# A change to a kernel

A Trainium2 kernel in Tile. Each change is traced through the code before it is run; then its result is given, and at the end why.

## The inputs

From the reference program:

~~~python
D_MODEL = 1024
BATCH = 1
SEQ = 512
DEPTH = 1
PLE_DIM = 256
MLA_HEADS = 8
MLA_NOPE_DIM = 64
MLA_ROPE_DIM = 32
MLA_V_DIM = 64
Q_LORA_RANK = 384
KV_LORA_RANK = 256
SB_HEADS = 8
SB_HEAD_DIM = 64
MLA_WIDTH = MLA_HEADS * MLA_V_DIM
SB_WIDTH = SB_HEADS * SB_HEAD_DIM
MIX_WIDTH = MLA_WIDTH + SB_WIDTH
IN_SPLITS = (Q_LORA_RANK,
             Q_LORA_RANK + KV_LORA_RANK,
             Q_LORA_RANK + KV_LORA_RANK + MLA_ROPE_DIM,
             Q_LORA_RANK + KV_LORA_RANK + MLA_ROPE_DIM + SB_WIDTH,
             Q_LORA_RANK + KV_LORA_RANK + MLA_ROPE_DIM + 2 * SB_WIDTH)
IN_COLS = Q_LORA_RANK + KV_LORA_RANK + MLA_ROPE_DIM + 3 * SB_WIDTH
ROPE_THETA = 10000.0
Q_BLOCK = 128
N_EXPERTS = 32
TOP_K = 4
D_FF = 1024
SWIGLU_LIMIT = 7.0
SWIGLU_ALPHA = 1.702
EXPERT_BLOCK = 128
RMS_EPS = 1e-6
MAX_POS_OFFSET = 4096
kernel_name = "hybrid_mla_stickbreak_moe_ple"
_drawn_inputs = setup_inputs
def setup_inputs(seed: int = 0) -> dict:
    key = jax.random.key(seed)
    ks = jax.random.split(key, 24)
    def nrm(k, shape, scale):
        return jax.random.normal(k, shape, jnp.float32) * scale
    def gain(k, shape):
        return 1.0 + 0.05 * jax.random.normal(k, shape, jnp.float32)
    offsets = jax.random.randint(ks[2], (BATCH, 1), 0, MAX_POS_OFFSET, dtype=jnp.int32)
    positions = offsets + jnp.arange(SEQ, dtype=jnp.int32)[None, :]
    return {
        'x': nrm(ks[0], (BATCH, SEQ, D_MODEL), 1.0),
        'p': nrm(ks[1], (DEPTH, BATCH, SEQ, PLE_DIM), 1.0),
        'positions': positions,
        'w_in': nrm(ks[3], (DEPTH, D_MODEL, IN_COLS), D_MODEL ** -0.5),
        'g_attn': gain(ks[4], (DEPTH, D_MODEL)),
        'g_cq': gain(ks[5], (DEPTH, Q_LORA_RANK)),
        'w_uq': nrm(ks[6], (DEPTH, Q_LORA_RANK, MLA_HEADS * (MLA_NOPE_DIM + MLA_ROPE_DIM)), Q_LORA_RANK ** -0.5),
        'g_ckv': gain(ks[7], (DEPTH, KV_LORA_RANK)),
        'w_ukv': nrm(ks[8], (DEPTH, KV_LORA_RANK, MLA_HEADS * (MLA_NOPE_DIM + MLA_V_DIM)), KV_LORA_RANK ** -0.5),
        'g_out_mla': gain(ks[9], (DEPTH, MLA_WIDTH)),
        'g_out_sb': gain(ks[10], (DEPTH, SB_WIDTH)),
        'w_o': nrm(ks[11], (DEPTH, MIX_WIDTH, D_MODEL), MIX_WIDTH ** -0.5),
        'g_moe': gain(ks[12], (DEPTH, D_MODEL)),
        'w_router': nrm(ks[13], (DEPTH, D_MODEL, N_EXPERTS), D_MODEL ** -0.5),
        'b_router': nrm(ks[14], (DEPTH, N_EXPERTS), 0.01),
        'w_gu': nrm(ks[15], (DEPTH, N_EXPERTS, D_MODEL, 2 * D_FF), D_MODEL ** -0.5),
        'b_gu': nrm(ks[16], (DEPTH, N_EXPERTS, 2 * D_FF), 0.01),
        'w_dn': nrm(ks[17], (DEPTH, N_EXPERTS, D_FF, D_MODEL), D_FF ** -0.5),
        'b_dn': nrm(ks[18], (DEPTH, N_EXPERTS, D_MODEL), 0.01),
        'g_ple': gain(ks[19], (DEPTH, D_MODEL)),
        'w_ple_gate': nrm(ks[20], (DEPTH, D_MODEL, D_MODEL), D_MODEL ** -0.5),
        'w_ple_proj': nrm(ks[21], (DEPTH, PLE_DIM, D_MODEL), PLE_DIM ** -0.5),
        'g_final': gain(ks[22], (D_MODEL,)),
    }
def setup_inputs(seed=0):
    import zlib
    import numpy as np
    out = dict(_drawn_inputs(seed))
    spreads = {}
    factors = {'b_router': 2.859, 'b_gu': 8.0, 'b_dn': 8.0, 'g_ple': 8.0}
    for name, (base, spread) in spreads.items():
        noise = np.random.default_rng([zlib.crc32(name.encode()), seed]).standard_normal(out[name].shape)
        drawn = base * np.exp(spread * noise) if base else spread * noise
        out[name] = __import__('jax').numpy.asarray(drawn.astype(out[name].dtype))
    for name, factor in factors.items():
        out[name] = (out[name] * factor).astype(out[name].dtype)
    return out
~~~

## The kernel

This version passes the check below. Parts that the changes do not touch are left out, as marked.

~~~python
import math
from contextlib import ExitStack
import concourse.bass as bass
import concourse.tile as tile
from concourse import mybir
from concourse.bass import ds
from concourse._compat import with_exitstack
F32 = mybir.dt.float32
F16 = mybir.dt.float16
BF16 = mybir.dt.bfloat16
I32 = mybir.dt.int32
U32 = mybir.dt.uint32
AF = mybir.ActivationFunctionType
OP = mybir.AluOpType
AX = mybir.AxisListType
PSUM = bass.MemoryType.PSUM
P = 128
D = 1024
SEQ = 512
NT = SEQ // P
KD = D // P
NE = 32
TOPK = 4
EPS = 1e-6
# ... lines 25 to 35 left out
def hybrid_layer(ctx: ExitStack, tc: tile.TileContext, x, p, positions, w_in, g_attn, g_cq, w_uq, g_ckv,
                 w_ukv, g_out_mla, g_out_sb, w_o, g_moe, w_router, b_router, w_gu, b_gu, w_dn, b_dn,
                 g_ple, w_ple_gate, w_ple_proj, g_final, out):
    nc = tc.nc
    V, A, G, PE, SY = nc.vector, nc.scalar, nc.gpsimd, nc.tensor, nc.sync
    def bc(ap, n):
        return ap.to_broadcast(n)
# ... lines 43 to 46 left out
    cst = ctx.enter_context(tc.tile_pool(name="cst", bufs=1))
    rawp = ctx.enter_context(tc.tile_pool(name="rawp", bufs=2))
    hlp = ctx.enter_context(tc.tile_pool(name="hlp", bufs=2))
    small = ctx.enter_context(tc.tile_pool(name="small", bufs=2))
    raw2 = ctx.enter_context(tc.tile_pool(name="raw2", bufs=2, reuse_waits="tile"))
    hl2 = ctx.enter_context(tc.tile_pool(name="hl2", bufs=1, reuse_waits="tile"))
    s8p = ctx.enter_context(tc.tile_pool(name="s8p", bufs=2, reuse_waits="tile"))
# ... lines 54 to 56 left out
    ap_ = att.enter_context(tc.tile_pool(name="att", bufs=1, reuse_waits="tile"))
    po = att.enter_context(tc.tile_pool(name="po", bufs=2, space=PSUM, reuse_waits="tile"))
    pz = att.enter_context(tc.tile_pool(name="pz", bufs=2, space=PSUM, reuse_waits="tile"))
    pm = att.enter_context(tc.tile_pool(name="pm", bufs=2, space=PSUM, reuse_waits="tile"))
    def tmp32():
        return ap_.tile([P, 512], F32, name="t32", tag="t32", bufs=6)
    def load(name, ap, kk, n, eng=None, pool=None):
        r = (pool or rawp).tile([P, 4096], F32, name="raw", tag="raw")
        v = r[:, :kk * n].rearrange("p (k n) -> p k n", k=kk)
        if ap is not None:
            (eng or SY).dma_start(v, ap)
        return v
    def split_pieces(v, n):
        t = hlp.tile([P, 2, 4096], F16, name="whl", tag="raw")
        hv, lv = (t[:, q].rearrange("p (k n) -> p k n", k=v.shape[1]) for q in range(2))
        w = v.shape[2] // n
        for m in range(n):
            q = slice(m * w, (m + 1) * w)
# ... lines 75 to 80 stand in the diff
        hv, lv = (t[:, q, :kk * n].rearrange("p (k n) -> p k n", k=kk) for q in range(2))
        if scales is None:
            for k in range(0, kk, -(-kk // 2)):
                q = slice(k, min(kk, k + -(-kk // 2)))
                A.activation(hv[:, q], v[:, q], AF.Copy, scale=SW)
                V.scalar_tensor_tensor(lv[:, q], v[:, q], SW, hv[:, q], op0=OP.mult, op1=OP.subtract)
        else:
            for k in range(kk):
                A.activation(hv[:, k], v[:, k], AF.Copy, scale=scales[:, k:k + 1])
                V.scalar_tensor_tensor(lv[:, k], v[:, k], scales[:, k:k + 1], hv[:, k], op0=OP.mult,
                                       op1=OP.subtract)
        return hv, lv
    def kview(ap):
        return ap.rearrange("(k p) f -> p k f", p=P)
    acc = cst.tile([P, NT, D], F32, name="acc")
    xv = x.rearrange("(i p) d -> p i d", p=P)
    for i in range(NT):
        SY.dma_start(acc[:, i], xv[:, i])
    wiv = kview(w_in)
    r_qs = load("qs", None, KD, 512)
    for m in range(4):
        SY.dma_start(r_qs[:, :, m * P:(m + 1) * P], wiv[:, :, 672 + m * P:672 + (m + 1) * P])
    posi = ap_.tile([NT, 2 * P], I32, name="posi", tag="t16h", bufs=T16)[:, :P]
    A.dma_start(posi, positions[0].rearrange("(i p) -> i p", p=P))
    t_ = tmp32()
    rows, jp, posr = t_[:48, :P], t_[:, P:2 * P], t_[:NT, 2 * P:3 * P]
    r0 = 0
    gcol = {}
    for name, g in (("attn", g_attn), ("cq", g_cq), ("ckv", g_ckv), ("om", g_out_mla), ("os", g_out_sb),
                    ("moe", g_moe), ("ple", g_ple)):
        n = g.shape[1] // P
        A.dma_start(rows[r0:r0 + n], g[0].rearrange("(k p) -> k p", p=P))
        gcol[name] = (r0, n)
        r0 += n
    G.iota(jp, pattern=[[1, P]], base=0, channel_multiplier=-1, allow_small_or_imprecise_dtypes=True)
    identf = cst.tile([P, P], F32, name="identf")
    V.tensor_scalar(identf, jp, 0.0, None, op0=OP.is_equal)
    ident = cst.tile([P, P], F16, name="ident")
    V.tensor_copy(ident, identf)
    identb = ap_.tile([P, P], BF16, name="identb")
    V.tensor_copy(identb, identf)
    cmask = ap_.tile([P, P], BF16, name="cmask")
    V.tensor_scalar(cmask, jp, 0.0, NEG, op0=OP.is_gt, op1=OP.mult)
    smask = ap_.tile([P, P], BF16, name="smask")
    V.tensor_scalar(smask, jp, 0.0, NEG, op0=OP.is_le, op1=OP.mult)
# ... lines 126 to 131 left out
    before = cst.tile([P, P], F16, name="before")
    V.tensor_scalar(before, jp, 0.0, None, op0=OP.is_gt)
    slots = cst.tile([P, P], F16, name="slots")
    G.iota(slots, pattern=[[1, P]], base=-SHIFT, channel_multiplier=0, allow_small_or_imprecise_dtypes=True)
    slotf = cst.tile([P, P], F32, name="slotf")
    G.iota(slotf, pattern=[[1, P]], base=0, channel_multiplier=0, allow_small_or_imprecise_dtypes=True)
    pcol = cst.tile([P, 1], F32, name="pcol")
    G.iota(pcol, pattern=[[0, 1]], base=0, channel_multiplier=1, allow_small_or_imprecise_dtypes=True)
    mhalf = cst.tile([P, 8], F32, name="mhalf")
# ... lines 141 to 146 left out
    def rstd_of(ss, n, mul=1.0, name="rs"):
# ... lines 148 to 155 left out
        A.activation(hi, src, AF.Copy, scale=scale)
        V.scalar_tensor_tensor(lo, src, scale, hi, op0=OP.mult, op1=OP.subtract)
    def mm3(ps, ah, al, bh, bl, first, last):
        PE.matmul(ps, ah, bh, start=first, stop=False, skip_group_check=True)
        PE.matmul(ps, ah, bl, start=False, stop=False, skip_group_check=True)
        PE.matmul(ps, al, bh, start=False, stop=last, skip_group_check=True)
    def mmp(name="mm"):
        return pm.tile([P, 512], F32, name=name, tag="mm")
    def ptp():
        return mmp("tp")
# ... lines 166 to 169 left out
    gw = cst.tile([P, 48], F32, name="gw")
# ... lines 171 to 185 left out
    V.tensor_scalar(nrd, nrd, -MAGIC, None, op0=OP.add)
    c1 = 6.28125
    c2 = float(np.float32(np.floor((2 * math.pi - c1) * 2 ** 21) / 2 ** 21))
    c3 = 2 * math.pi - c1 - c2
    for c in (c1, c2, c3):
        V.scalar_tensor_tensor(ang, nrd, -c, ang, op0=OP.mult, op1=OP.add)
    V.tensor_scalar(ang, ang, math.pi, -math.pi, op0=OP.min, op1=OP.max)
    sin_t = ap_.tile([P, NT, 16], F32, name="sin_t")
    A.activation(sin_t, ang, AF.Sin)
    V.scalar_tensor_tensor(ang, ang, -1.0, ang, op0=OP.mult, op1=OP.max)
    V.tensor_scalar(ang, ang, -1.0, math.pi / 2, op0=OP.mult, op1=OP.add)
    cos_t = ap_.tile([P, NT, 16], F32, name="cos_t")
    sin_i = A.activation(cos_t, ang, AF.Sin)
    junk = cst.tile([P, D], BF16, name="junk")
    epsc = cst.tile([P, 1], F32, name="epsc")
    V.memset(epsc, EPS)
    xs2 = [s8p.tile([P, 2, D], F32, name="xs", tag="s8") for _ in range(2)]
    xs = [xs2[i // 2][:, i % 2] for i in range(NT)]
    for i in range(NT):
        ss = small.tile([P, 1], F32, name="ss", bufs=4)
        A.activation(junk, acc[:, i], AF.Square, accum_out=ss)
        sq_ = A.activation(ss, ss, AF.Sqrt, scale=1.0 / D, bias=epsc)
        r = small.tile([P, 1], F32, name="rx", bufs=4)
        V.reciprocal(r, ss)
        V.tensor_scalar(xs[i], acc[:, i], r, None, op0=OP.mult)
    pl_ = A.preload_act_table_set("natural_log_exp_and_others")
# ... lines 212 to 214 left out
    t_ = raw2.tile([P, 2, KD, SEQ], F16, name="uT", tag="raw")
    uTh, uTl = t_[:, 0], t_[:, 1]
    for k in range(KD):
        ps = mmp("xtp")
        for i in range(NT):
            PE.transpose(ps[:, i * P:(i + 1) * P], xs[i][:, k * P:(k + 1) * P], identf)
        hl(uTh[:, k], uTl[:, k], ps, gc("attn")[:, k:k + 1])
    sqh = s8p.tile([P, 8, SEQ], F16, name="sqh", tag="s8")
    sql = s8p.tile([P, 8, SEQ], F16, name="sql", tag="s8")
    def sb_unit(w, off, m, scale):
        ps = mmp()
        for k in range(KD):
            mm3(ps, w[0][:, k, m * P:(m + 1) * P], w[1][:, k, m * P:(m + 1) * P], uTh[:, k], uTl[:, k],
                k == 0, k == KD - 1)
        hl(sqh[:, off + m], sql[:, off + m], ps, scale / S)
    def tok_proj(ps, ah, al, w, c0, c1):
# ... lines 231 to 236 stand in the diff
    vsh, vsl, cqh, cql = t_[:, :4], t_[:, 4:8], t_[:, 8:11], t_[:, 11:14]
    def vs_unit(i, w):
        ps = mmp()
        tok_proj(ps, tk(uTh, i), tk(uTl, i), w, 0, 512)
        hl(vsh[:, i], vsl[:, i], ps, SX / S)
    ckh = ap_.tile([P, 2, SEQ], F16, name="ckh", tag="m2", bufs=2)
    ckl = ap_.tile([P, 2, SEQ], F16, name="ckl", tag="m2", bufs=2)
    kr = ap_.tile([P, NT, 32], F32, name="kr")
    cs3 = ap_.tile([P, 3, 384], F32, name="cs", tag="cs")
# ... lines 246 to 252 stand in the diff
        A.activation(cs[:, :n], ps[:, :n], AF.Copy, scale=1.0 / S)
        A.activation(junk[:, :n], ps[:, :n], AF.Square, scale=1.0 / S, accum_out=ss)
        r = rstd_of(ss, n)
        V.tensor_scalar(cs[:, :n], cs[:, :n], r, None, op0=OP.mult)
        if nr:
            V.tensor_scalar(kr[:, i], ps[:, n:n + nr], 1.0 / S, None, op0=OP.mult)
            rope(kr[:, i:i + 1], i, 1)
        def rest():
            tp = ptp()
# ... lines 262 to 268 stand in the diff
        t = small.tile([P, 2, 8, 16], F32, name="rt", tag="rt", bufs=1)
        x1, x2 = x12[:, :, :16], x12[:, :, 16:]
        t1, t2 = t[:, 0, :h], t[:, 1, :h]
        V.tensor_tensor(t1, x2, sb, op=OP.mult)
        V.tensor_tensor(t2, x1, sb, op=OP.mult)
        V.tensor_tensor(x1, x1, cb, op=OP.mult)
        V.tensor_tensor(x2, x2, cb, op=OP.mult)
        V.tensor_tensor(x1, x1, t1, op=OP.subtract)
        V.tensor_tensor(x2, x2, t2, op=OP.add)
    wrt = ap_.tile([P, KD, NE], F32, name="wrt")
    SY.dma_start(wrt, kview(w_router[0]))
    brt = ap_.tile([P, NE], F32, name="brt")
    SY.dma_start(brt, b_router.to_broadcast([P, NE]))
    rmoe = ap_.tile([P, NT], F32, name="rmoe")
# ... lines 283 to 285 left out
    btab = rm.tile([64, 2 * D], F16, name="btab")
    uhl = []
# ... lines 288 to 291 left out
    def router_w():
        V.tensor_scalar(erow, slotf[:96, :NE].rearrange("p (o e) -> p o e", o=1).to_broadcast([96, 3, NE]), -1.0, 31.0,
                        op0=OP.mult, op1=OP.add)
        V.tensor_scalar(erow[:, :, 0:1], erow[:, :, 0:1], 200000.0, None, op0=OP.add)
        V.tensor_scalar(erow[:, :, 1:2], erow[:, :, 1:2], 100000.0, None, op0=OP.add)
        t96 = tmp32()[:96, :96]
        V.tensor_tensor(t96, erow.rearrange("p a e -> p (a e)"), identf[:96, :96], op=OP.mult)
        V.tensor_reduce(ecol, t96, axis=AX.X, op=OP.add)
        V.memset(permbd, 0.0)
        V.tensor_tensor(st256, identf[:64, 0:2], identf[:64, 32:34], op=OP.add)
        V.tensor_scalar(st256, st256, SW, None, op0=OP.mult)
        V.tensor_tensor(wrt, wrt, gc("moe").rearrange("p (k o) -> p k o", o=1).to_broadcast([P, KD, NE]), op=OP.mult)
        V.tensor_scalar(brt, brt, SX, None, op0=OP.mult)
    def bias_l():
        later["bgr"] = load("bgu", None, 1, 2 * D)[:, 0]
        for q in range(2):
            SY.dma_start(later["bgr"][q * 32:(q + 1) * 32], b_gu)
    def bias_w():
        b = later["bgr"]
        for c in range(0, 2 * D, 512):
            t = ap_.tile([P, 512], F16, name="bth", tag="t16h", bufs=T16)[32:64]
# ... lines 313 to 318 stand in the diff
    kT = {}
    def head_transposes(t, th, tl):
        for g in range(2):
            ps = ptp()
            for h in range(4):
                PE.transpose(ps[:96, h * P:(h + 1) * P], t[:, g * 4 + h], identf)
            hl(th[:, g * 4:(g + 1) * 4], tl[:, g * 4:(g + 1) * 4],
               ps[:96].rearrange("p (h t) -> p h t", h=4), SX)
    def kv_unit(i):
        if i == 0:
            t_ = raw2.tile([P, 2, 8, SEQ], F16, name="kT", tag="raw")
            kT[0], kT[1] = t_[:, 0], t_[:, 1]
        t = ap_.tile([P, 8, 96], F32, name="kt", tag="qkt", bufs=2)
# ... lines 332 to 338 stand in the diff
            vl = vml[:, i, hg * 256:(hg + 1) * 256].rearrange("p (h c) -> p h c", h=4)
            hl(vh, vl, v[:, :, 64:], SX / S)
        later["k", i] = lambda: head_transposes(t, tk(kT[0][:96], i), tk(kT[1][:96], i))
    t_ = hl2.tile([P, 2, 8, SEQ], F16, name="qT", tag="raw")
    qT = [t_[:, 0], t_[:, 1]]
    def q_unit(i):
# ... lines 345 to 351 stand in the diff
        later["q", i] = lambda: head_transposes(t, tk(qT[0][:96], i), tk(qT[1][:96], i))
    def tmp16():
        return (ap_.tile([P, 512], F16, name="t16h", tag="t16h", bufs=T16),
                ap_.tile([P, 512], F16, name="t16l", tag="t16l", bufs=T16))
    def sb_stages(i, hs, o):
        w = len(hs) * (i + 1) * P
        q_ = slice(i * P, (i + 1) * P)
        st = {}
        def blk(t, n, j):
            c = (n * (i + 1) + j) * P
            return t[:, c:c + P]
        def scores():
            z = pz.tile([P, 512], F32, name="z", tag="z")
            first = True
            for n, h in enumerate(hs):
                pp = slice((h % 2) * 64, (h % 2) * 64 + 64)
                for j in range(i + 1):
                    k_ = slice(j * P, (j + 1) * P)
                    mm3(blk(z, n, j), sqh[pp, 4 + h // 2, k_], sql[pp, 4 + h // 2, k_], sqh[pp, h // 2, q_],
                        sql[pp, h // 2, q_], first, False)
                    first = False
                PE.matmul(blk(z, n, i), identb, smask, start=False, stop=True, skip_group_check=True)
            st["z"] = z
        def soft():
            t = tmp32()[:, :w]
            zz = st["z"][:, :w]
            A.activation(t, zz, AF.Abs)
            A.activation(t, t, AF.Exp, scale=-1.0)
            A.activation(t, t, AF.Ln, bias=1.0)
            V.scalar_tensor_tensor(t, zz, 0.0, t, op0=OP.max, op1=OP.add)
            sh, sl = tmp16()
            V.tensor_copy(sh[:, :w], t)
            V.tensor_tensor(sl[:, :w], t, sh[:, :w], op=OP.subtract)
            st["s"] = sh, sl
        def sums():
            for n in range(len(hs)):
                for j in range(i + 1):
                    for jj in range(j, i + 1):
                        for s_ in st["s"]:
                            PE.matmul(blk(st["z"], n, j), ntri if jj == j else nones, blk(s_, n, jj), start=False,
                                      stop=jj == i, skip_group_check=True)
        def probs():
            t = tmp32()[:, :w]
            A.activation(t, st["z"][:, :w], AF.Exp)
            ah, al = tmp16()
# ... lines 397 to 399 left out
        def pv():
            ah, al = st["a"]
# ... lines 402 to 407 left out
    def mla_stages(i, hs, o, rsum):
        n = (i + 1) * P
        w = len(hs) * n
        st = {}
        def scores():
            qh, ql = (tk(t_, i) for t_ in qT)
            ps = pz.tile([P, 512], F32, name="s", tag="s")
            for m, h in enumerate(hs):
                r = ps[:, m * n:(m + 1) * n]
                mm3(r, qh[:96, h], ql[:96, h], kT[0][:96, h, :n], kT[1][:96, h, :n], True, False)
                PE.matmul(r[:, n - P:], identb, cmask, start=False, stop=True, skip_group_check=True)
            st["s"] = ps
        def soft():
            ps = st["s"]
            mx = small.tile([P, 4], F32, name="mx", bufs=4)
# ... lines 423 to 425 left out
            pt = tmp32()
            for m, h in enumerate(hs):
                A.activation(pt[:, m * n:(m + 1) * n], ps[:, m * n:(m + 1) * n], AF.Exp, scale=sc,
                             bias=mx[:, m:m + 1], accum_out=rsum()[:, h:h + 1])
            st["p"] = pt
        def transposes():
            for c in range(0, w, P):
                PE.transpose(st["s"][:, c:c + P], st["p"][:, c:c + P], identf)
        def parts():
            st["h"] = tmp16()
            hl(st["h"][0][:, :w], st["h"][1][:, :w], st["s"][:, :w], 1024.0)
        def pv():
            ph, pl = st["h"]
            for m, h in enumerate(hs):
                for j in range(i + 1):
                    c = m * n + j * P
                    mm3(o()[:, h], ph[:, c:c + P], pl[:, c:c + P], vmh[:, j, h * 64:(h + 1) * 64],
                        vml[:, j, h * 64:(h + 1) * 64], j == 0, j == i)
        return scores, soft, transposes, parts, pv
    def units(i):
        g = {3: 1, 2: 1, 1: 2, 0: 4}[i]
        if g > 1:
            return [list(range(a + b, a + b + 2 * g, 2)) for b in range(0, 8, 2 * g) for a in range(2)]
        return [[h] for h in range(8)]
    mT = {}
# ... lines 451 to 459 stand in the diff
            acco[i, g] = po.tile([P, 8, 64], F32, name="o%d" % g, tag="o")
        return acco[i, g]
    def rsum_of(i):
        if i not in rs_t:
            rs_t[i] = small.tile([P, 8], F32, name="rsum", bufs=3)
        return rs_t[i]
    def group_out(i, g):
        ps = acco.pop((i, g))
        o = ap_.tile([P, 512], F32, name="o", tag="qkt", bufs=2)
        if g == 0:
            rsum = rs_t.pop(i)
            rr = small.tile([P, 8], F32, name="rr")
            V.tensor_scalar(rsum, rsum, 1024.0 * SX, None, op0=OP.mult)
            V.reciprocal(rr, rsum)
            V.tensor_tensor(o.rearrange("p (h d) -> p h d", h=8), ps,
                            rr.rearrange("p (h o) -> p h o", o=1).to_broadcast([P, 8, 64]), op=OP.mult)
        else:
            A.activation(o, ps.rearrange("p h d -> p (h d)"), AF.Copy, scale=1.0 / (1024.0 * SX))
        ss = small.tile([P, 1], F32, name="sso", bufs=4)
        A.activation(junk[:, :512], o, AF.Square, accum_out=ss)
        r = rstd_of(ss, 512)
        V.tensor_scalar(o, o, r, None, op0=OP.mult)
        def rest():
            if i not in mT:
                mT[i] = (ap_.tile([P, KD, P], F16, name="mTh", tag="m2", bufs=2),
                         ap_.tile([P, KD, P], F16, name="mTl", tag="m2", bufs=2))
            tp = ptp()
            for k in range(4):
                PE.transpose(tp[:, k * P:(k + 1) * P], o[:, k * P:(k + 1) * P], identf)
            hl(mT[i][0][:, g * 4:(g + 1) * 4], mT[i][1][:, g * 4:(g + 1) * 4],
               tp.rearrange("p (k t) -> p k t", k=4), SX)
# ... lines 491 to 521 stand in the diff
        i8 = small.tile([P, 8], U32, name="i8v")
        V.max(t8, lg)
        V.max_index(i8, t8, lg)
        idf = small.tile([P, 4], F32, name="idf")
        V.tensor_copy(idf, i8[:, :4])
        eq = small.tile([P, 4, 2 * NE], F32, name="eq", tag="rt", bufs=1)[:, :, :NE]
        V.tensor_tensor(eq, slotf[:, :NE].rearrange("p (o e) -> p o e", o=1).to_broadcast([P, 4, NE]),
                        idf.rearrange("p (k o) -> p k o", o=1).to_broadcast([P, 4, NE]), op=OP.is_equal)
        with nc.allow_low_precision(reason="zeros and one 1"):
            V.tensor_reduce(M16[:, i], eq.rearrange("p k e -> p e k"), axis=AX.X, op=OP.add)
        for ii in range(NT - 1, i - 1, -1):
            PE.matmul(ps[:, NE:2 * NE], before if ii == i else onesm, M16[:, ii], start=ii == NT - 1, stop=ii == i)
        V.scalar_tensor_tensor(posf[:, i], M16[:, i], -float(SHIFT), ps[:, NE:2 * NE], op0=OP.mult, op1=OP.add)
        def gates():
            nmx = small.tile([P, 1], F32, name="nmx")
            V.tensor_scalar(nmx, t8[:, 0:1], -1.0 / SX, None, op0=OP.mult)
            ex = small.tile([P, NE], F32, name="ex")
            A.activation(ex, lg, AF.Exp, scale=1.0 / SX, bias=nmx)
            V.tensor_tensor(ex, ex, M16[:, i], op=OP.mult)
            gs = small.tile([P, 1], F32, name="gs")
            V.tensor_reduce(gs, ex, axis=AX.X, op=OP.add)
            V.reciprocal(gs, gs)
            V.tensor_scalar(gs, gs, SX, None, op0=OP.mult)
            hl(X3[:, i, 0], X3[:, i, 1], ex, gs)
        return gates
    def u_parts(i, q):
        c = slice(q * 512, (q + 1) * 512)
# ... lines 549 to 571 stand in the diff
            gu, dn = w_gu[reg], w_dn[reg]
        else:
            gu = w_gu[ds(reg, 1)].rearrange("o d f -> (o d) f")
            dn = w_dn[ds(reg, 1)].rearrange("o d f -> (o d) f")
        gv, dv = kview(gu), kview(dn)
        r = []
        for q in (0, 2, 1, 3):
            r.append(lambda pool=None, q=q: load("gu", gv[:, :, q * 512:(q + 1) * 512], KD, 512, pool=pool))
        for q in range(2):
            r.append(lambda pool=None, q=q: load("dn", dv[:, q * 4:(q + 1) * 4], 4, D, pool=pool))
# ... lines 582 to 584 left out
    loaders["t"] = [lambda pool: load("pj", kview(w_ple_proj[0]), 2, D, pool=pool),
                    lambda pool: load("g0", wpv[:, :, :512], KD, 512, pool=pool),
                    lambda pool: load("g1", wpv[:, :, 512:], KD, 512, pool=pool)]
    def load_chunk(s_, q):
        if s_ not in loaders:
            reg = s_ if s_ < 2 else SY.value_load(order[0:1, s_:s_ + 1], min_val=0, max_val=NE - 1)
# ... lines 591 to 597 left out
    def issue(upto):
        nonlocal nld
        while nld < min(upto, len(jobs)) and (jobs[nld][0] in (0, 1) or "order" in later):
            raws[jobs[nld]] = load_chunk(*jobs[nld])
            nld += 1
    NATIVE = [c < 128 for c in CAPS]
    def advance(upto):
        nonlocal nsp, nhl
        while nsp <= min(upto, len(jobs) - 1):
            issue(nsp + RUN)
            j = jobs[nsp]
            if j[1] == 5 and NATIVE[j[0]]:
                parts[j] = None
            else:
                parts[j] = split(raws[j], pool=hlp if nhl % 3 else hl2)
                nhl += 1
            nsp += 1
# ... lines 615 to 620 stand in the diff
        sb_unit(w_qs, 0, m, 0.5)
    w_ks = split(r_ks)
    r_vs = load("vs", wiv[:, :, 1696:2208], KD, 512)
    for m in range(4):
        sb_unit(w_ks, 4, m, 0.25)
    w_vs = split(r_vs)
    r_cq = load("cq", wiv[:, :, 0:384], KD, 384)
    for i in range(NT):
# ... lines 629 to 636 stand in the diff
    def uq_w():
        wq["kv"] = split(later["r_ukv"], gc("ckv", gw))
# ... lines 639 to 724 stand in the diff
    ph_ = moe.enter_context(tc.tile_pool(name="ph", bufs=4, space=PSUM, reuse_waits="tile"))
    py_ = moe.enter_context(tc.tile_pool(name="py", bufs=2, space=PSUM, reuse_waits="tile"))
    pg_ = moe.enter_context(tc.tile_pool(name="pg", bufs=2, space=PSUM, reuse_waits="tile"))
    uh, ul = uhl
    issue(RUN)
    def pg(name="pg"):
        return pg_.tile([P, 512], F32, name=name, tag="pg")
    slots2 = mk.tile([P, P], F16, name="slots2")
    G.iota(slots2.rearrange("p (a s) -> p a s", a=2), pattern=[[0, 2], [1, 64]], base=-SHIFT, channel_multiplier=0,
# ... lines 734 to 741 left out
    def sort_rank():
        M3 = mk.tile([P, NT, 3, NE], F16, name="M3")
        V.tensor_copy(M3, M16.rearrange("p i (o e) -> p i o e", o=1).to_broadcast([P, NT, 3, NE]))
        cps = pg()
        for i in range(NT):
            PE.matmul(cps[:96, 0:NE], onesm[:, :96], M16[:, i], start=i == 0, stop=i == NT - 1)
        for i in range(NT):
            PE.matmul(cps[:96, NE:NE + 1], M3[:, i].rearrange("p a e -> p (a e)"), onesm[:, :1], start=i == 0,
                      stop=i == NT - 1)
        krow = mk.tile([96, NE], F32, name="krow")
        V.scalar_tensor_tensor(krow, cps[:96, :NE], 32.0, erow[:, 0], op0=OP.mult, op1=OP.add)
        kcol = mk.tile([96, 1], F32, name="kcol")
        V.scalar_tensor_tensor(kcol, cps[:96, NE:NE + 1], 32.0, ecol, op0=OP.mult, op1=OP.add)
# ... lines 755 to 758 left out
        V.tensor_scalar(gtm, krow, kcol, None, op0=OP.is_gt)
        V.tensor_reduce(rank, gtm, axis=AX.X, op=OP.add)
# ... lines 761 to 765 left out
    def sort_cols():
        xps = pg_.tile([P, 1024], F16, name="xps", tag="pg")
        for i in range(NT):
            PE.transpose(xps[:96, i * P:(i + 1) * P], X3[:, i].rearrange("p a e -> p (a e)"), ident)
# ... lines 770 to 800 left out
        V.tensor_scalar(nb, over, 0.0, None, op0=OP.is_gt)
# ... lines 802 to 807 left out
        V.tensor_tensor_scan(cb, nb, zr, 0.0, op0=OP.add, op1=OP.add)
        V.tensor_copy(tot, cb[0:1, NE - 1:NE])
        bpos = mk.tile([P, 1], F32, name="bpos")
        V.tensor_scalar(tb, cb, pcol, None, op0=OP.is_le)
        V.tensor_reduce(bpos, tb, axis=AX.X, op=OP.add)
# ... lines 813 to 815 left out
        V.tensor_tensor(fs, cb, nb, op=OP.subtract)
# ... lines 817 to 820 left out
        V.tensor_tensor(tb, boh, fs, op=OP.mult)
# ... lines 822 to 852 left out
    def gather(oh, gate, c, dup, parts=True):
# ... lines 854 to 858 left out
        for n in range(2 if parts else 1):
            us = (uhl[n],) if parts else uhl
# ... lines 861 to 869 left out
        ps = pg()
# ... lines 871 to 876 left out
        tp = pg_.tile([P, 1024], F16, name="ohT_ps", tag="pg")
# ... lines 878 to 911 left out
    def act_split(lv, c):
        t = mp.tile([P, 4, 2, P], F16, name="acts", bufs=2)
        w = c if c <= 64 else P
        ah, al = t[:, :, 0, :c], t[:, :, 1, :c]
        if c <= 64:
            t = t.rearrange("p m a c -> p m (a c)")
            ah, al = t[:, :, :c], t[:, :, c:2 * c]
        hl(ah, al, lv, SX / S)
        return (t[:, :, :2 * c] if c <= 64 else None), ah, al
    def down(y, act, raw, w, j, c, last):
        for m in range(4):
            for n in range(2):
                first, end = j == 0 and m == 0, last and m == 3
# ... lines 925 to 928 left out
                both, ah, al = act
# ... lines 930 to 943 left out
    def combine(group):
        for i in range(NT):
            for n in range(2):
                ps = pg()
                last = len(group) - 1
# ... lines 949 to 954 left out
    def overflow():
        nover = nc.values_load(tot[0:1, 0:1], min_val=0, max_val=MAXBLK)
        with tc.For_i(0, nover, 1) as b:
# ... lines 958 to 961 left out
            st = mp.tile([P, 1], F32, name="st")
# ... lines 963 to 992 left out
    for ns_, s_ in enumerate(RUNS):
# ... lines 994 to 1004 left out
        for j in range(2):
            w = take(s_, 4 + j)
            raw = raws.pop((s_, 4 + j))
# ... lines 1008 to 1022 left out
        return pt_.tile([P, 512], F32, name=name, tag="tp")
# ... lines 1024 to 1030 left out
        ps = tps_()
# ... lines 1032 to 1043 left out
    for i in range(NT):
        ss = small.tile([P, 1], F32, name="ss", bufs=4)
# ... lines 1046 to 1051 left out
        ps = tps_()
# ... lines 1053 to 1056 left out
    for i in range(NT):
# ... lines 1058 to 1064 left out
        ss = small.tile([P, 1], F32, name="ssf", bufs=4)
# ... lines 1066 to 1073 left out
def kernel(**inputs):
# ... lines 1075 to 1081 left out
    for name in _INS:
        a = _np.ascontiguousarray(inputs[name])
        arrays[f"in_{name}_dram"] = a
        args.append(nc.dram_tensor(f"in_{name}_dram", a.shape, _mybir.dt.from_np(a.dtype), kind="ExternalInput").ap())
    for i, (shape, dtype) in enumerate(_OUTS):
        dt = _mybir.dt.from_np(_np.dtype(dtype))
        args.append(nc.dram_tensor(f"out_{i}_dram", shape, dt, kind="ExternalOutput").ap())
# ... lines 1089 to 1093 left out
~~~

## The check

Each version is built for the chip and then run in the instruction-level simulator with its race detector on. The run must end, and the outputs must be finite and agree with the reference within bounds. A version can fail by a data race, a semaphore race, a deadlock, NaN or inf, wrong values, a read of memory that it has not written, or a refusal by the build. The simulator fills memory that was never written with NaN and refuses most reads of bytes that still belong to an earlier tile. Tile gives a tile its slot at its first write; tiles of one tag take their slots in the order in which the code first writes them, while other ready work may be reordered; a deadlock over slots is found when the kernel is built.

## Change 1, to the kernel above

~~~diff
--- before.py
+++ after.py
@@ -75,6 +75,15 @@
             A.activation(hv[:, :, q], v[:, :, q], AF.Copy, scale=SW)
             V.scalar_tensor_tensor(lv[:, :, q], v[:, :, q], SW, hv[:, :, q], op0=OP.mult, op1=OP.subtract)
         return hv, lv
+    def split_steps(v, scales, key):
+        kk, n = v.shape[1], v.shape[2]
+        t = hlp.tile([P, 2, 4096], F16, name="whl", tag="raw")
+        hv, lv = (t[:, q, :kk * n].rearrange("p (k n) -> p k n", k=kk) for q in range(2))
+        wq[key] = hv, lv
+        for k in range(kk):
+            A.activation(hv[:, k], v[:, k], AF.Copy, scale=scales[:, k:k + 1])
+            V.scalar_tensor_tensor(lv[:, k], v[:, k], scales[:, k:k + 1], hv[:, k], op0=OP.mult, op1=OP.subtract)
+            yield 0.6 * n
     def split(v, scales=None, pool=None):
         kk, n = v.shape[1], v.shape[2]
         t = (pool or hlp).tile([P, 2, 4096], F16, name="whl", tag="raw")
@@ -231,6 +240,11 @@
         kk = w[0].shape[1]
         for k in range(kk):
             mm3(ps, ah[:, k], al[:, k], w[0][:, k, c0:c1], w[1][:, k, c0:c1], k == 0, k == kk - 1)
+    def tok_steps(ps, ah, al, w, c0, c1):
+        kk = w[0].shape[1]
+        for k in range(kk):
+            mm3(ps, ah[:, k], al[:, k], w[0][:, k, c0:c1], w[1][:, k, c0:c1], k == 0, k == kk - 1)
+            yield 1.26 * (c1 - c0)
     def tk(t, i):
         return t[:, :, i * P:(i + 1) * P]
     t_ = raw2.tile([P, 16, 512], F16, name="vscq", tag="raw")
@@ -246,7 +260,7 @@
     ncs = [0]
     def c_unit(i, w, n, nr, th, tl):
         ps = mmp()
-        tok_proj(ps[:, :n + nr], tk(uTh, i), tk(uTl, i), w, 0, n + nr)
+        yield from tok_steps(ps[:, :n + nr], tk(uTh, i), tk(uTl, i), w, 0, n + nr)
         ss = small.tile([P, 1], F32, name="ssc", bufs=4)
         cs = cs3[:, ncs[0] % 3]
         ncs[0] += 1
@@ -262,7 +276,7 @@
             for k in range(n // P):
                 PE.transpose(tp[:, k * P:(k + 1) * P], cs[:, k * P:(k + 1) * P], identf)
             hl(tk(th, i), tk(tl, i), tp[:, :n].rearrange("p (k t) -> p k t", t=P), SX)
-        return rest
+        later[i, n] = rest
     def rope(x12, i, h):
         cb = cos_t[:, i:i + 1].to_broadcast([P, h, 16])
         sb = sin_t[:, i:i + 1].to_broadcast([P, h, 16])
@@ -313,6 +327,7 @@
             A.activation(btab[0:32, c:c + 512], b[0:32, c:c + 512], AF.Copy, scale=SX)
             A.activation(t, b[32:64, c:c + 512], AF.Copy, scale=SX)
             V.scalar_tensor_tensor(btab[32:64, c:c + 512], b[32:64, c:c + 512], SX, t, op0=OP.mult, op1=OP.subtract)
+            yield 300
     wq = {}
     vmh = ap_.tile([P, NT, 512], F16, name="vmh")
     vml = ap_.tile([P, NT, 512], F16, name="vml")
@@ -332,7 +347,7 @@
         V.tensor_copy(t[:, :, 64:], kr[:, i:i + 1].to_broadcast([P, 8, 32]))
         for hg in range(2):
             ps = mmp()
-            tok_proj(ps, tk(ckh, i), tk(ckl, i), wq["kv"], hg * 512, (hg + 1) * 512)
+            yield from tok_steps(ps, tk(ckh, i), tk(ckl, i), wq["kv"], hg * 512, (hg + 1) * 512)
             v = ps.rearrange("p (h c) -> p h c", h=4)
             A.activation(t[:, hg * 4:(hg + 1) * 4, :64], v[:, :, :64], AF.Copy, scale=1.0 / S)
             vh = vmh[:, i, hg * 256:(hg + 1) * 256].rearrange("p (h c) -> p h c", h=4)
@@ -345,7 +360,7 @@
         t = ap_.tile([P, 8, 96], F32, name="qt", tag="qkt", bufs=2)
         for hg in range(2):
             ps = mmp()
-            tok_proj(ps[:, :384], tk(cqh, i), tk(cql, i), wq["q"], hg * 384, (hg + 1) * 384)
+            yield from tok_steps(ps[:, :384], tk(cqh, i), tk(cql, i), wq["q"], hg * 384, (hg + 1) * 384)
             A.activation(t[:, hg * 4:(hg + 1) * 4], ps[:, :384].rearrange("p (h c) -> p h c", h=4), AF.Copy,
                          scale=1.0 / S)
         rope(t[:, :, 64:], i, 8)
@@ -451,9 +466,16 @@
     dense = []
     def fill(ns):
         while dense and ns > 0:
-            c, f = dense.pop(0)
-            f()
-            ns -= c
+            d = dense[0]
+            if callable(d):
+                dense.pop(0)
+                d()
+                ns -= 300
+                continue
+            try:
+                ns -= next(d)
+            except StopIteration:
+                dense.pop(0)
     acco, rs_t = {}, {}
     def acc_o(i, g):
         if (i, g) not in acco:
@@ -491,31 +513,40 @@
         return rest
     def wo_unit(i, n):
         ps = mmp()
-        tok_proj(ps, *mT[i], wq["o", n], 0, 512)
+        yield from tok_steps(ps, *mT[i], wq["o", n], 0, 512)
         V.scalar_tensor_tensor(acc[:, i, n * 512:(n + 1) * 512], ps, 1.0 / S, acc[:, i, n * 512:(n + 1) * 512],
                                op0=OP.mult, op1=OP.add)
-    def route_a(i):
-        ss = small.tile([P, 1], F32, name="ssm", bufs=4)
-        A.activation(junk, acc[:, i], AF.Square, accum_out=ss)
-        G.tensor_scalar(rmoe[:, i:i + 1], ss, 1.0 / D, EPS, op0=OP.mult, op1=OP.add)
-        G.tensor_tensor(rmoe[:, i:i + 1], rmoe[:, i:i + 1], mhalf[:, :1], op=OP.pow)
-        hT = []
-        for q in range(2):
-            tp = ptp()
-            for k in range(4):
-                PE.transpose(tp[:, k * P:(k + 1) * P], acc[:, i, (q * 4 + k) * P:(q * 4 + k + 1) * P], identf)
-            t = tmp32()
-            if q:
-                V.tensor_copy(t, tp)
-            else:
-                A.activation(t, tp, AF.Copy)
-            hT.append(t)
-        later["h", i] = hT
-    def route_b(i):
-        hT = later.pop(("h", i))
-        ps = mmp()
-        for k in range(KD):
-            PE.matmul(ps[:, :NE], hT[k // 4][:, (k % 4) * P:(k % 4 + 1) * P], wrt[:, k], start=k == 0, stop=k == KD - 1)
+    def route_half(i, q, st, last=False):
+        c = slice(q * 512, (q + 1) * 512)
+        if not q:
+            st["ss"] = small.tile([P, 2], F32, name="ssm", bufs=4)
+            st["ps"] = pz.tile([P, 512], F32, name="lps", tag="s") if last else mmp("lps")
+        tp = pz.tile([P, 512], F32, name="htp", tag="z") if last else ptp()
+        for k in range(4):
+            PE.transpose(tp[:, k * P:(k + 1) * P], acc[:, i, (q * 4 + k) * P:(q * 4 + k + 1) * P], identf)
+        A.activation(junk[:, :512], acc[:, i, c], AF.Square, accum_out=st["ss"][:, q:q + 1])
+        t = tmp32()
+        if q:
+            V.tensor_copy(t, tp)
+        else:
+            A.activation(t, tp, AF.Copy)
+        if q:
+            r = rmoe[:, i:i + 1]
+            G.tensor_tensor(r, st["ss"][:, 0:1], st["ss"][:, 1:2], op=OP.add)
+            G.tensor_scalar(r, r, 1.0 / D, EPS, op0=OP.mult, op1=OP.add)
+            G.tensor_tensor(r, r, mhalf[:, :1], op=OP.pow)
+        yield 450
+        for k in range(4):
+            PE.matmul(st["ps"][:, :NE], t[:, k * P:(k + 1) * P], wrt[:, q * 4 + k], start=q + k == 0, stop=q + k == 4)
+        yield 450
+    def route(i):
+        st = {}
+        yield from route_half(i, 0, st)
+        yield from route_half(i, 1, st)
+        gates = route_top(i, st["ps"])
+        yield 300
+        gates()
+    def route_top(i, ps):
         lg = small.tile([P, NE], F32, name="lg")
         V.scalar_tensor_tensor(lg, ps[:, :NE], rmoe[:, i:i + 1], brt, op0=OP.mult, op1=OP.add)
         t8 = small.tile([P, 8], F32, name="t8v")
@@ -549,23 +580,27 @@
         un = tmp32()
         V.scalar_tensor_tensor(un, acc[:, i, c], rmoe[:, i:i + 1], gmb[:, c], op0=OP.mult, op1=OP.mult)
         hl(uhl[0][:, i, c], uhl[1][:, i, c], un, SX)
-    def run_units(us, ns):
-        n = len(us)
+    def run_ticks(ticks):
+        n = len(ticks)
         for k in range(n + 2):
-            now = us[k] if k < n else []
-            prev = us[k - 1] if 0 < k <= n else []
-            old = us[k - 2] if k >= 2 else []
-            for u in prev:
+            now, ns, pre = ticks[k] if k < n else ([], FLUSH, None)
+            prev = ticks[k - 1][0] if 0 < k <= n else []
+            old = ticks[k - 2][0] if k >= 2 else []
+            if pre is not None:
+                pre()
+            for u, _ in prev:
                 u[2]()
-            for u in now:
+            for u, _ in now:
                 u[0]()
-            for u in prev:
+            for u, _ in prev:
                 u[3]()
-            for u in now:
+            for u, _ in now:
                 u[1]()
             fill(ns)
-            for u in old:
+            for u, end in old:
                 u[4]()
+                if end is not None:
+                    end()
     later = {}
     def chunk_loads(reg):
         if isinstance(reg, int):
@@ -615,6 +650,7 @@
     def take(s_, q):
         advance(jobs.index((s_, q)) + AHEAD)
         return parts.pop((s_, q))
+    FLUSH = 2600
     w_qs = split_pieces(r_qs, 4)
     r_ks = load("ks", wiv[:, :, 1184:1696], KD, 512)
     for m in range(4):
@@ -629,8 +665,6 @@
         vs_unit(i, w_vs)
     w_cq = split(r_cq)
     r_ckv = load("ckv", wiv[:, :, 384:672], KD, 288)
-    def c_first(i, w, n, nr, th, tl):
-        later[i, n] = c_unit(i, w, n, nr, th, tl)
     def ckv_w():
         later["w"] = split(r_ckv)
         later["r_uq"] = load("uq", kview(w_uq), 3, 768)
@@ -639,86 +673,106 @@
         wq["q"] = split(later["r_uq"], gc("cq", gw))
     def ukv_l():
         later["r_ukv"] = load("ukv", kview(w_ukv), 2, 1024)
+    def ckv_unit(i):
+        yield from c_unit(i, later["w"], 256, 32, ckh, ckl)
+    def call(*key):
+        dense.append(lambda: later.pop(key)())
     for i in range(NT):
-        dense.append((3900, lambda i=i: c_first(i, w_cq, 384, 0, cqh, cql)))
+        dense.append(c_unit(i, w_cq, 384, 0, cqh, cql))
         if i == 1:
-            dense.append((0, ckv_w))
+            dense.append(ckv_w)
         if i:
-            dense.append((200, lambda i=i: later[i - 1, 384]()))
-    dense.append((0, ukv_l))
+            call(i - 1, 384)
+    dense.append(ukv_l)
     for i in range(NT):
-        dense.append((2900, lambda i=i: c_first(i, later["w"], 256, 32, ckh, ckl)))
-        dense.append((200, (lambda i=i: later[i - 1, 256]()) if i else (lambda: later[3, 384]())))
+        dense.append(ckv_unit(i))
+        call(*((i - 1, 256) if i else (3, 384)))
         if i == 0:
-            dense.append((0, uq_w))
-    dense.append((200, lambda: later[3, 256]()))
+            dense.append(uq_w)
+    call(3, 256)
     for i in range(NT):
-        dense.append((2600, lambda i=i: kv_unit(i)))
-        dense.append((400, lambda i=i: later["k", i]()))
-    dense.append((2900, lambda: q_unit(3)))
-    dense.append((400, lambda: later["q", 3]()))
+        dense.append(kv_unit(i))
+        call("k", i)
+    dense.append(q_unit(3))
+    call("q", 3)
     def sb_units(i):
         return [sb_stages(i, hs, lambda: acc_o(i, 1)) for hs in units(i)]
     def mla_units(i):
         return [mla_stages(i, hs, lambda: acc_o(i, 0), lambda: rsum_of(i)) for hs in units(i)]
-    def zipped(a, b):
+    rest1 = {}
+    def zipped(a, b, ns, end, pre=None):
         n = max(len(a), len(b))
         r = []
         for k in range(n):
-            r.append(a[k * len(a) // n:(k + 1) * len(a) // n] + b[k * len(b) // n:(k + 1) * len(b) // n])
+            us = a[k * len(a) // n:(k + 1) * len(a) // n] + b[k * len(b) // n:(k + 1) * len(b) // n]
+            us = [(u, None) for u in us]
+            if k == n - 1:
+                us[-1] = (us[-1][0], end)
+            r.append((us, ns, None if k else pre))
         return r
-    def wo_split(n):
-        wq["o", n] = split(later["r_wo", n], gw[:, gcol["om"][0]:gcol["om"][0] + 8])
-    run_units([[u] for u in sb_units(3)], 6200)
-    fill(1e9)
     def wo_load(n):
         later["r_wo", n] = load("wo%d" % n, kview(w_o)[:, :, n * 512:(n + 1) * 512], KD, 512)
-    gmb = ap_.tile([P, 1152], F32, name="gmb", tag="cs")
-    SY.dma_start(gmb[:, :D], g_moe[0:1].to_broadcast([P, D]))
-    bias_l()
-    wo_load(0)
-    dense.append((0, bias_w))
-    dense.append((0, lambda: wo_load(1)))
-    for i in (2, 1, 0):
-        dense.append((2900, lambda i=i: q_unit(i)))
-        dense.append((400, lambda i=i: later["q", i]()))
-    dense.append((0, router_w))
-    rest = [group_out(3, 1)]
-    run_units(zipped(mla_units(3), sb_units(2)), 1300)
-    fill(1e9)
-    def route(i):
-        later["g", i] = route_b(i)
-    for i in (3, 2, 1, 0):
-        rest.append(group_out(i, 0))
+    def wo_split(n):
+        yield from split_steps(later["r_wo", n], gw[:, gcol["om"][0]:gcol["om"][0] + 8], ("o", n))
+    def first_end():
+        rest1[3] = group_out(3, 1)
+    def first_pre():
+        nonlocal gmb
+        fill(1e9)
+        gmb = ap_.tile([P, 1152], F32, name="gmb", tag="cs")
+        SY.dma_start(gmb[:, :D], g_moe[0:1].to_broadcast([P, D]))
+        bias_l()
+        wo_load(0)
+        dense.append(bias_w())
+        dense.append(lambda: wo_load(1))
+        dense.append(q_unit(2))
+        call("q", 2)
+        dense.append(wo_split(0))
+        for i in (1, 0):
+            dense.append(q_unit(i))
+            call("q", i)
+        dense.append(router_w)
+    def tile_end(i):
+        rest0 = group_out(i, 0)
+        fill(1e9)
+        rest1.pop(i)()
+        if i:
+            rest1[i - 1] = group_out(i - 1, 1)
         if i == 3:
-            dense.append((0, lambda: wo_split(0)))
-            dense.append((0, lambda: wo_split(1)))
-            dense.append((0, lambda: issue(2)))
+            dense.append(wo_split(1))
+            dense.append(lambda: issue(2))
         if i == 1:
-            dense.append((0, lambda: issue(3)))
-            uhl += [s8p.tile([P, NT, D], F16, name=n_, tag="s8") for n_ in ("uh", "ul")]
-            for ii in (3, 2):
-                for q in range(2):
-                    dense.append((300, lambda ii=ii, q=q: u_parts(ii, q)))
-        if i == 0:
-            dense.append((0, lambda: advance(0)))
-        for f in rest:
-            dense.append((250, f))
+            dense.append(lambda: issue(3))
+            uhl.extend(s8p.tile([P, NT, D], F16, name=n_, tag="s8") for n_ in ("uh", "ul"))
+        if not i:
+            return rest0
+        dense.append(rest0)
         for n in range(2):
-            dense.append((5200, lambda i=i, n=n: wo_unit(i, n)))
-            if i == 0:
-                dense.append((0, lambda n=n: u_parts(1, n)))
-        dense.append((1700, lambda i=i: route_a(i)))
-        dense.append((1000, lambda i=i: route(i)))
-        if i:
-            dense.append((0, lambda i=i: later["g", i]()))
-            rest = [group_out(i - 1, 1)]
-            us = zipped(mla_units(i - 1), sb_units(i - 2) if i > 1 else [])
-            run_units(us, 11000 / (len(us) + 2))
-    fill(1e9)
+            dense.append(wo_unit(i, n))
+            if i == 1:
+                dense.extend(lambda n=n, q=q: u_parts(3 - n, q) for q in range(2))
+        dense.append(route(i))
+    def last_end():
+        later["rest0"] = tile_end(0)
+    gmb = None
+    run_ticks(zipped(sb_units(3), [], 6200, first_end)
+              + zipped(mla_units(3), sb_units(2), 1300, lambda: tile_end(3), first_pre)
+              + zipped(mla_units(2), sb_units(1), 1600, lambda: tile_end(2))
+              + zipped(mla_units(1), sb_units(0), 2600, lambda: tile_end(1))
+              + zipped(mla_units(0), [], 2600, last_end))
+    later.pop("rest0")()
+    advance(0)
+    for q in range(2):
+        u_parts(1, q)
+    st = {}
+    for n in range(2):
+        dense.append(wo_unit(0, n))
+        dense.append(route_half(0, n, st, True))
+        fill(1e9)
+    top = route_top(0, st["ps"])
     for q in range(2):
         u_parts(0, q)
-    later["g", 0]()
+    top()
     att.close()
     moe = ExitStack()
     mp = mk = moe.enter_context(tc.tile_pool(name="moe", bufs=1, reuse_waits="tile"))
~~~

### Trace

1. Hunks in order.
 - `split_steps`: tag "raw" of `hlp` (2 slots), one k row per step, registers `wq[key]` first.
 - `tok_steps`: `tok_proj` with a yield per k.
 - `c_unit`, `bias_w`, `kv_unit`, `q_unit`, `wo_unit` become generators; `c_unit` stores `later[i, n]`.
 - `fill`: steps generators or calls functions.
 - `route_a`/`route_b` become `route_half`, `route`, `route_top`: `small` "ssm" grows to [P, 2]; tags "mm", "z", "s", "t32".
 - `run_ticks` replaces `run_units`: one pipeline with `pre` and `end` hooks.
 - Driver: `first_pre`, `first_end`, `tile_end`, `last_end`; tag "qkt" (2 slots), "m2", "cs", "s8", raw slots; `wo_split(0)` moves ahead of `q_unit(1)`.

2. Are names bound when the lazy bodies run? A generator is not `callable`, so `fill` takes the `next(d)` branch; an ended one is popped. `ckv_unit` reads `later["w"]` at its first step, after `ckv_w` in the list. `call(*key)` captures its own tuple: `later[i, n]`, `later["k", i]`, `later["q", i]` are set at the end of the generator just before it. `nonlocal gmb` binds to `gmb = None` in the enclosing function, and `first_pre` replaces it long before any `u_parts`. `wo_unit` evaluates `*mT[i], wq["o", n]` at its first step. Nothing unbound.

3. Ticks. sb(3) is k=0..7, mla(3)+sb(2) k=8..15, mla(2)+sb(1) k=16..23, mla(1)+sb(0) k=24..27, mla(0) k=28,29, and k=30,31 flush. An `end` runs two ticks after its last unit: `first_end` at 9, `tile_end(3)` at 17, (2) at 25, (1) at 29, (0) at 31. sb(1) has 4 units in 8 ticks, `b[k*4//8:(k+1)*4//8]`, so the last falls at k=7; sb(0)'s second falls in the last of 4. The hook sits on the last unit of the tick, after both `u[4]`.

4. Does the merged pipeline overfill "o" (2 PSUM slots)? `acc_o(3,1)` is popped at tick 9. The first pv of phase 2 is tick 10, taking (3,0) and (2,1). `tile_end(3)` at 17 emits `group_out(3, 0)` and `group_out(2, 1)`; the next pv is tick 18. Likewise 25 against 26. (0,1) is taken by `tile_end(1)` at 29, and (0,0) first written at 30. At most two live. Tags "z" and "s" hold the new and the previous unit: at most one sb and one mla unit per tick, two slots each.

5. Can "qkt" form a cycle? `first_end` writes `o` of (3,1), released only by `rest1.pop(3)()` at tick 17. If some `qt` were first written after `o` of (3,0) as well, it would wait for releases behind its own PSUM tiles. The budget decides. Tick 8 (1300): four bias yields, end, `wo_load(1)`. Tick 9: `q_unit(2)` three yields of 484. Tick 10: three more. Tick 11: end, call, four split yields of 307. Tick 12: four split yields leave 72, then one q(1) yield. Tick 13: three. Tick 14: two, end, call, one q(0) yield. Tick 15: three, its `t` already written. Tick 16 (1600): two, end, call leaves 332, `router_w`. The list is empty at tick 17, so (3,0) takes the slot that q(0)'s emitted transposes free. No cycle.

6. Later trips of "qkt": `rest1.pop(3)()` is emitted before `group_out(2, 1)`, giving its slot. `rest0` of 3 stands third in the list, after 2458 + 300; 1600 per tick for eight ticks passes it before `group_out(2, 0)` at 25. For i=2 `rest0` is first; for i=1 it follows one `issue(3)`, done in tick 30's 2600. The slots turn over in emitted order.

7. Tag "mm" with a suspended generator: does another taker get in between? Ticks use only "z", "s", "o". `tile_end` calls `group_out` (no "mm") and then `fill(1e9)` before `rest1.pop(i)()`. Inside `route_half`, `tp` and `lps` occupy two banks; the second `tp` reuses the first's after the emitted copy. The list runs serially, so two suffice. In the last trip they are "z" and "s", whose units have all ended.

8. Accumulation in `route_half`: start at q+k==0 only at (0,0); stop at q+k==4 only at (1,3), since k stops at 3. The rank matmuls then start in the same bank at columns 32..63. By the Trainium skill's PSUM page, first_mm clears bits, not data, so logits stay readable, and their accumulation is complete.

9. Values: two half sums, `A.activation(junk[:, :512], acc[:, i, c]...)`, are added on GpSimd from SBUF, then 1/D, EPS, pow: the same quantity. For i=0, half 0 reads acc columns 0..511 after `wo_unit(0, 0)` updates just those; half 1 follows `wo_unit(0, 1)`. `M16[:, ii]` for ii≥i exists since order is 3,2,1,0.

10. Tag "t32" (6): `t` crosses one yield, and at least one step runs per tick; the units add about three tiles between. It stays below six. For "t16h", `T16` stands in unseen lines. At tick 8's bias step, up to three unit tiles plus one bias tile are live, under the pipeline's own steady five.

11. Weights in `hlp`: by phase 2 the slots hold kv and q. `wo_split(0)` takes kv's, all kv units emitted before it; `wo_split(1)` at tile 3 takes q's after q(0). Raw: bgr and wo0, then wo1 after `bias_w` has ended; `issue(2)` follows both splits. `advance(0)` has nhl=0, hence `hl2`, where qT's last read was mla(0) scores. The load-pool choice is on unseen lines; the order of issue(2), issue(3), advance(0) is unchanged.

12. `mT` in "m2": `rest1.pop(i)()` creates the pair after `fill(1e9)` emitted both `wo_unit(i+1, n)`; the first pair follows all reads of ckh/ckl. `gmb` in "cs" follows the drain of the `cs3` readers. uh/ul in "s8" come at tick 29, after sb(0) ended.

13. `u_parts(3 - n, q)`: rows 3 and 2 have rmoe, since `route(2)` drained in `tile_end(1)`. Row 1 follows `tile_end(0)`'s drain, row 0 its second half. `uh`, `ul` are fully written, and `X3[:, i, 0]` and `X3[:, i, 1]` by each `gates`.

14. Weighing: no fault is found. The riskiest change is `group_out(3, 1)` holding a "qkt" slot while q units are stepped; the tick-16 count closes it. Remaining risk lies in slot pressure at the left-out constants. The version is expected to pass.

Verdict before the run: it passes the check (chance of passing: 83 in 100).

### Result

The version passed the check.

## Why change 1 passed

A near version read memory that it had not written, or went out of bounds:

~~~text
RuntimeError: Attempt to read data for sbuf tensor uh_3556 (id: 398) accessed memory that's potentially conflicting with
  - sqh_270 (line 231, id: 43)
~~~

From that version to this one:

~~~diff
--- before.py
+++ after.py
@@ -751,5 +751,5 @@
             dense.append(wo_unit(i, n))
             if i == 1:
-                dense.extend(lambda q=q: u_parts(3 - n, q) for q in range(2))
+                dense.extend(lambda n=n, q=q: u_parts(3 - n, q) for q in range(2))
         dense.append(route(i))
     def last_end():
~~~

The place that could most easily have broken is the deferred normalisation of rows 3 and 2. `tile_end(1)` appends `lambda n=n, q=q: u_parts(3 - n, q)` inside `for n in range(2)`, and `fill` calls these entries only after the loop has ended. `dense.extend` consumes its generator expression at once, so `n=n` stores 0 and then 1. The four calls are `u_parts(3, 0)`, `u_parts(3, 1)`, `u_parts(2, 0)` and `u_parts(2, 1)`. With rows 1 and 0 written in the driver, all of `uh` and `ul` is covered.

The near version kept only `q=q`. Its lambdas looked up `n` when called, when it was 1, so row 2 was written twice and row 3 never. The two s8p tiles share tag "s8" with `sqh` and `sql`. The later read of `uh` met bytes still belonging to `sqh`, as the message names. That row 3 is the part read is likely, since the message gives no row.

The deciding rule is one of Python, not of the chip: a closure reads a loop variable at call time, while a default argument fixes it at definition. The message confirms the effect.

The merged pipeline also holds. `group_out(i, 0)` takes the second "qkt" slot while the tile of `(i, 1)` still holds the first. `tile_end` then runs `fill(1e9)` and `rest1.pop(i)()`, so the tile of `(i, 1)` is released before `group_out(i - 1, 1)` takes a slot.

The trace in hindsight. The forecast was right. Step 13 decided the row coverage and step 5 the slot order, but step 13 never said that `n=n` binds the row, and step 2 checked names without loop variables. Step 2 is also false in saying that each `call` key is set by the generator just before it. That holds for the "k" and "q" keys, but `call(i - 1, 384)` stands after `c_unit(i, ...)` and reads what `c_unit(i - 1, ...)` stored, and the 256 keys and `call(3, 384)` likewise come after a later entry. The setter still stands earlier in the list, so nothing is unbound.

Step 6 is false in "1600 per tick for eight ticks": after `tile_end(3)` at tick 17, ticks 18 to 23 are six at 1600, and ticks 24 and 25 have 2600. The 2758 of work still ends well before tick 25.

Step 10 rested on the unseen `T16` and gave its "steady five" without a count; step 11 assumed that `nhl` starts at 0, on an unseen line. The pass settles for the simulator that these slots suffice.

To carry over. When direct calls are turned into deferred lambdas appended inside a loop, check that every loop variable used in the body is bound as a default, and list which tile rows the deferred calls then write.
